# A change to a kernel

A Trainium2 kernel in raw Bass. Each change is traced through the code before it is run; then its result is given, and at the end why.

## The inputs

From the reference program:

~~~python
D_MODEL = 1024
BATCH = 1
SEQ = 256
DEPTH = 2
F32 = jnp.float32
GRID_W = 64
CTX_LEN = 256
N_MIXERS = 2
N_MLSTM_LAYERS = (DEPTH + 1) // 2
N_DIFF_LAYERS = DEPTH // 2
EPS = 1e-6
M_HEADS = 4
M_HEAD_DIM = D_MODEL // M_HEADS
M_CONV_W = 5
M_CHUNK = 64
M_GATES = 4 * M_HEADS
M_IN = 4 * D_MODEL + M_GATES
D_HEADS = 8
D_HEAD_DIM = D_MODEL // (2 * D_HEADS)
D_V_DIM = 2 * D_HEAD_DIM
D_IN = 3 * D_MODEL
Q_BLOCK = 128
ROPE_BASE = 10000.0
ROPE_FREQS = D_HEAD_DIM // 4
N_GROUPS = 4
EXPERTS_PER_GROUP = 8
N_EXPERTS = N_GROUPS * EXPERTS_PER_GROUP
TOP_K = 2
D_EXPERT = 512
MOE_BLOCK = 128
kernel_name = 'hybrid_mlstm_diffattn_hmoe'
_drawn_inputs = setup_inputs
def setup_inputs(seed: int = 0) -> dict:
    key = jax.random.key(seed)
    ks = jax.random.split(key, 32)
    nrm = lambda k, shape, s: s * jax.random.normal(k, shape, F32)
    d = D_MODEL
    f_bias = jnp.tile(jnp.linspace(3.0, 6.0, M_HEADS), 2)[None]
    return {
        'x': nrm(ks[0], (BATCH, SEQ, d), 1.0),
        'c': nrm(ks[1], (BATCH, d), 1.0),
        'ctx': nrm(ks[2], (BATCH, CTX_LEN, d), 1.0),
        'c_ctx': nrm(ks[3], (d,), 1.0),
        'ada_w': nrm(ks[4], (DEPTH, d, 6 * d), 0.5 * d ** -0.5),
        'ada_b': nrm(ks[5], (DEPTH, 6 * d), 0.02),
        'norm1_g': 1.0 + nrm(ks[6], (DEPTH, d), 0.1),
        'norm2_g': 1.0 + nrm(ks[7], (DEPTH, d), 0.1),
        'm_w_in': nrm(ks[8], (N_MLSTM_LAYERS, d, M_IN), d ** -0.5),
        'm_conv_w': nrm(ks[9], (N_MLSTM_LAYERS, M_CONV_W, 2 * d), M_CONV_W ** -0.5),
        'm_conv_b': nrm(ks[10], (N_MLSTM_LAYERS, 2 * d), 0.02),
        'm_gate_b': jnp.concatenate([nrm(ks[11], (N_MLSTM_LAYERS, 2 * M_HEADS), 0.1),
                                     f_bias + nrm(ks[12], (N_MLSTM_LAYERS, 2 * M_HEADS), 0.01)], axis=-1),
        'm_out_g': 1.0 + nrm(ks[13], (N_MLSTM_LAYERS, d), 0.1),
        'm_w_out': nrm(ks[14], (N_MLSTM_LAYERS, d, d), d ** -0.5),
        'd_w_in': nrm(ks[15], (N_DIFF_LAYERS, d, D_IN), d ** -0.5),
        'd_q_g': 1.0 + nrm(ks[16], (N_DIFF_LAYERS, D_HEAD_DIM), 0.1),
        'd_k_g': 1.0 + nrm(ks[17], (N_DIFF_LAYERS, D_HEAD_DIM), 0.1),
        'd_lq1': nrm(ks[18], (N_DIFF_LAYERS, D_HEAD_DIM), 0.1),
        'd_lk1': nrm(ks[19], (N_DIFF_LAYERS, D_HEAD_DIM), 0.1),
        'd_lq2': nrm(ks[20], (N_DIFF_LAYERS, D_HEAD_DIM), 0.1),
        'd_lk2': nrm(ks[21], (N_DIFF_LAYERS, D_HEAD_DIM), 0.1),
        'd_sub_g': 1.0 + nrm(ks[22], (N_DIFF_LAYERS, D_V_DIM), 0.1),
        'd_w_out': nrm(ks[23], (N_DIFF_LAYERS, d, d), d ** -0.5),
        'r_grp_w': nrm(ks[24], (DEPTH, d, N_GROUPS), d ** -0.5),
        'r_grp_b': nrm(ks[25], (DEPTH, N_GROUPS), 0.01),
        'r_exp_w': nrm(ks[26], (DEPTH, d, N_EXPERTS), d ** -0.5),
        'r_exp_b': nrm(ks[27], (DEPTH, N_EXPERTS), 0.01),
        'e_w_gu': nrm(ks[28], (DEPTH, N_EXPERTS, d, 2 * D_EXPERT), d ** -0.5),
        'e_w_dn': nrm(ks[29], (DEPTH, N_EXPERTS, D_EXPERT, d), D_EXPERT ** -0.5),
    }
def setup_inputs(seed=0):
    import zlib
    import numpy as np
    out = dict(_drawn_inputs(seed))
    spreads = {}
    factors = {'m_conv_b': 8.0,
     'd_q_g': 3.934,
     'd_k_g': 4.108,
     'd_lq2': 5.287,
     'd_lk2': 4.321,
     'd_sub_g': 2.981,
     'r_grp_b': 6.91,
     'r_exp_b': 5.373}
    for name, (base, spread) in spreads.items():
        noise = np.random.default_rng([zlib.crc32(name.encode()), seed]).standard_normal(out[name].shape)
        drawn = base * np.exp(spread * noise) if base else spread * noise
        out[name] = jnp.asarray(drawn.astype(out[name].dtype))
    for name, factor in factors.items():
        out[name] = (out[name] * factor).astype(out[name].dtype)
    return out
~~~

## The kernel

This version passes the check below. Parts that the changes do not touch are left out, as marked.

~~~python
import math
from contextlib import ExitStack
import concourse.bass as bass
from concourse import mybir
from concourse.alu_op_type import AluOpType as ALU
F32 = mybir.dt.float32
I32 = mybir.dt.int32
U32 = mybir.dt.uint32
ACT = mybir.ActivationFunctionType
AX_X = mybir.AxisListType.X
P = 128
D = 1024
KT = D // P
NCTX, NLAT = 256, 256
TOK = NCTX + NLAT
TILES = TOK // P
LAT = [2, 3]
ALL = [0, 1, 2, 3]
# ... lines 19 to 23 left out
DH, DDH, DDV = 8, 64, 128
LAMBDA_INIT = 0.8 - 0.6 * math.exp(-0.3)
NG, NPG = 4, 8
NE = NG * NPG
# ... lines 28 to 34 stand in the diff
W_AT = [2 * SLOT + WCH, 2 * SLOT + GU, 3 * SLOT]
X_AT = 3 * SLOT + WCH
ARENA = X_AT + TILES * D
NW = 3
STREAM = [("ada", 0, c) for c in range(4)]
# ... lines 40 to 47 left out
AT = {key: n for n, key in enumerate(STREAM)}
class Chain:
    def __init__(self, sem):
        self.sem, self.n = sem, 0
    def link(self, eng, ins):
        ins.then_inc(self.sem, 1)
        self.n += 1
        eng.wait_ge(self.sem, self.n)
def bc(ap, shape):
    return ap.to_broadcast(shape)
def hybrid_backbone(nc, x, c, ctx, c_ctx, ada_w, ada_b, norm1_g, norm2_g, m_w_in, m_conv_w,
                    m_conv_b, m_gate_b, m_out_g, m_w_out, d_w_in, d_q_g, d_k_g, d_lq1, d_lk1,
                    d_lq2, d_lk2, d_sub_g, d_w_out, r_grp_w, r_grp_b, r_exp_w, r_exp_b,
                    e_w_gu, e_w_dn, rope, out, debug=None):
    stack = ExitStack()
    sb = lambda name, shape, dt=F32: stack.enter_context(nc.sbuf_tensor(name, shape, dt))
    own = []
    def sem(name):
        if not own:
            return stack.enter_context(nc.semaphore(name))
        own[-1].append(nc.alloc_semaphore(name=name))
        return own[-1][-1]
# ... lines 70 to 76 left out
    arena = sb("arena", [P, ARENA])
    bank = [stack.enter_context(nc.psum_tensor(f"bank{i}", [P, HALF], F32)) for i in range(8)]
# ... lines 79 to 86 left out
    gu_w = [region(s * SLOT, KT, D) for s in range(3)]
    dn_w = [region(s * SLOT + GU, DE // P, D) for s in range(3)]
# ... lines 89 to 91 left out
    h2T = region(W_AT[2], KT, TOK)
    S1 = sb("S1", [P, 2, D])
    S2 = sb("S2", [P, 2, D + 16])
    MASK = sb("MASK", [P, 3, HALF])
    ident = sb("ident", [P, P])
    upto = sb("upto", [P, P])
    after = sb("after", [P, P])
    before = sb("before", [P, P])
    ones = sb("ones", [P, P])
    veca, vecb, vecc = (region(i * P, P) for i in range(3))
    rowv = region(3 * P, HALF)[0:1, :]
    vT = sb("vT", [P, 3, P])
    modT = sb("modT", [P, 2, 6 * KT, 2])
    rw = sb("rw", [P, KT, 64])
    rowb = sb("rowb", [P, HALF])
    sc = sb("sc", [P, KT, 32])
    small = sb("small", [P, 640])
# ... lines 109 to 120 stand in the diff
    N1G, N2G, CONVB, CONVW = 0, 16, 32, 48
# ... lines 122 to 129 stand in the diff
        kind, *at = STREAM[n]
        src = ada_w[at[0]] if kind == "ada" else WSRC[kind]
        src = src[:, at[-1] * HALF:(at[-1] + 1) * HALF].rearrange("(k p) n -> p k n", p=P)
        if n >= NW:
            eng.wait_ge(w_used, n - NW + 1)
        eng.dma_start(wch[n % NW], src).then_inc(w_loaded[n % NW], 16)
    def chunk(eng, n):
        eng.wait_ge(w_loaded[n % NW], 16 * (n // NW + 1))
        return wch[n % NW]
    def load_rw(eng, layer):
        with nc.allow_non_contiguous_dma(reason="narrow router weights"):
            eng.dma_start(rw[:, :, 0:NG], r_grp_w[layer].rearrange("(k p) n -> p k n", p=P)).then_inc(rw_loaded, 16)
            eng.dma_start(rw[:, :, NG:NG + NE], r_exp_w[layer].rearrange("(k p) n -> p k n", p=P)).then_inc(rw_loaded, 16)
    ada_mm, ada_cp, ada_tr, ada_out = sem("ada_mm"), sem("ada_cp"), sem("ada_tr"), sem("ada_out")
    adas = small[:, 384:640].rearrange("p (b n) -> p b n", b=2)
    ADA = [n for n, key in enumerate(STREAM) if key[0] == "ada"]
    def ada_multiply(pe, n):
# ... lines 147 to 150 left out
        for k in range(KT):
            for q in range(4):
                last = pe.matmul(bank[6][32 * q:32 * q + 32, 0:P], sc[:, k, :],
                                 w[:, k, q * P:(q + 1) * P], start=(k == 0), stop=(k == KT - 1),
                                 skip_group_check=True)
        last.then_inc(ada_mm, 1)
    def ada_turn(pe, n):
# ... lines 158 to 161 left out
        pe.transpose(bank[7][:, 0:P], adas[:, i % 2, :],
                     ident[:]).then_inc(ada_tr, 1)
# ... lines 164 to 170 left out
    def ada_finish(dve, n):
        i = ADA.index(n)
        _, layer, ci = STREAM[n]
        dve.wait_ge(ada_tr, i + 1)
        turned = bank[7][:, 0:P].rearrange("p (q s) -> p q s", q=4)
        bias = vT[:, 0, layer * 48 + ci * 4:layer * 48 + ci * 4 + 4].unsqueeze(2)
        dve.tensor_tensor(modT[:, layer, ci * 4:ci * 4 + 4, :], turned[:, :, 0:2], bc(bias, [P, 4, 2]),
                          ALU.add).then_inc(ada_out, 1)
    @phase
# ... lines 180 to 186 stand in the diff
                sp.dma_start(vecc[0:8, :], m_out_g[0].rearrange("(r p) -> r p", p=P)).then_inc(vec, 16)
                sp.dma_start(vecc[8:16, :], c[0].rearrange("(r p) -> r p", p=P)).then_inc(vec, 16)
                sp.dma_start(vecc[16:24, :], c_ctx.rearrange("(r p) -> r p", p=P)).then_inc(vec, 16)
                sp.dma_start(vecc[24:25, :], d_sub_g).then_inc(vec, 16)
                sp.dma_start(veca[0:96, :], ada_b.rearrange("l (r p) -> (l r) p", p=P)).then_inc(vec, 16)
                for n in range(7):
                    load_chunk(sp, n)
            @block.scalar
            def _(act):
# ... lines 196 to 199 left out
                parts = [(GATE_B, m_gate_b)]
                for layer in range(2):
                    parts += [(GRP + 36 * layer, r_grp_b[layer:layer + 1, :]), (GRP + 36 * layer + NG, r_exp_b[layer:layer + 1, :])]
                parts += [(QG, d_q_g), (KG, d_k_g), (LQ, d_lq1), (LQ + DDH, d_lk1), (LQ + 2 * DDH, d_lq2), (LQ + 3 * DDH, d_lk2)]
                for at, src in parts:
# ... lines 205 to 223 stand in the diff
                sel(ident[:], ones[:], ALU.is_equal, 1, -1, 0.0).then_inc(const, 1)
                sel(upto[:], ones[:], ALU.is_ge, -1, 1, 0.0).then_inc(const, 1)
                sel(after[:], ones[:], ALU.is_ge, 1, -1, 0.0).then_inc(const, 1)
                sel(before[:], ones[:], ALU.is_gt, -1, 1, 0.0).then_inc(const, 1)
# ... lines 228 to 231 left out
                pool.iota(iot[:, 0:NE], pattern=[[-1, NE]], base=NE, channel_multiplier=0).then_inc(const, 1)
                pool.iota(iot[:, NE:NE + NBMAX], pattern=[[B, NBMAX]], base=B, channel_multiplier=0).then_inc(const, 1)
            @block.vector
            def _(dve):
                dve.memset(eps[:], EPS).then_inc(scr, 1)
                dve.memset(sc[:], 0.0).then_inc(scr, 1)
                dve.memset(rw[:], 0.0).then_inc(scr, 1)
                dve.wait_ge(const, 12)
                dve.tensor_copy(iof[:, 0:NE + NBMAX], iot[:, 0:NE + NBMAX]).then_inc(scr, 1)
                dve.wait_ge(scr, 4)
                dve.wait_ge(vt_t, 3)
                dve.tensor_copy(vT[:, 0, 0:96], bank[0][:, 0:96]).then_inc(vt_r, 1)
                dve.tensor_copy(vT[:, 1, :], bank[0][:, 128:256]).then_inc(vt_r, 1)
                dve.tensor_copy(vT[:, 2, 0:25], bank[0][:, 256:281]).then_inc(vt_r, 1)
                dve.wait_ge(vt_t, 4)
                dve.tensor_copy(rowb[:, 0:NROW], bank[1][:, 0:NROW]).then_inc(rb, 1)
                for n in range(4):
                    ada_copy(dve, n)
                    ada_finish(dve, n)
            @block.tensor
            def _(pe):
                pe.wait_ge(const, 3)
                pe.wait_ge(vec, 16 * 9)
                pe.transpose(bank[0][:, 0:96], veca[0:96, :], ident[0:96, 0:96]).then_inc(vt_t, 1)
                pe.transpose(bank[0][:, 128:256], vecb[:], ident[:]).then_inc(vt_t, 1)
                pe.transpose(bank[0][:, 256:281], vecc[0:25, :], ident[0:25, 0:25]).then_inc(vt_t, 1)
                pe.wait_ge(rowl, 16 * 11)
                pe.matmul(bank[1][:, 0:NROW], ones[0:1, :], rowv[0:1, 0:NROW], start=True, stop=True).then_inc(vt_t, 1)
                pe.wait_ge(scr, 6)
                for n in range(4):
                    ada_multiply(pe, n)
                    ada_turn(pe, n)
                    pe.sem_inc(w_used, 1)
    @phase
    def norm(layer, which, tiles, dst, extra_sync=None):
# ... lines 267 to 272 left out
        sq, st, rs, a_, xn, tr, ev = (sem(f"norm{layer}{which}_{n}") for n in (
            "squares", "std", "rstd", "scale", "rows", "turned", "out"))
        with nc.Block() as block:
            @block.sync
            def _(sp):
                if extra_sync:
                    extra_sync(sp)
            @block.scalar
            def _(act):
                for i, t in enumerate(tiles):
                    if i:
                        act.wait_ge(sq, i)
                    act.activation(S2[:, 0, 0:D], X[:, t, :], ACT.Square, accum_out=ss[:, i:i + 1]).then_inc(sq, 1)
                act.wait_ge(sq, nt)
                act.activation(std[:, 0:nt], ss[:, 0:nt], ACT.Sqrt, bias=eps[:], scale=1.0 / D).then_inc(st, 1)
                act.wait_ge(a_, 1)
                for si in range(nt // 2):
                    s = tiles[2 * si] // 2
                    for k in (2, 3, 6, 7):
                        act.wait_ge(tr, KT * si + 2 * (k // 2) + 2)
                        act.activation(dst[:, k, 256 * s:256 * s + 256], bank[4 * si + k // 2][:, 256 * (k % 2):256 * (k % 2) + 256], ACT.Identity,
                                       bias=shift[:, k, s:s + 1], scale=A[:, k, s:s + 1]).then_inc(ev, 1)
            @block.vector
            def _(dve):
                dve.scalar_tensor_tensor(out=A, in0=scale, scalar=1.0, in1=bc(g, [P, KT, 2]), op0=ALU.add,
                                         op1=ALU.mult).then_inc(a_, 1)
# ... lines 299 to 301 left out
                dve.wait_ge(a_, 1)
                for si in range(nt // 2):
                    s = tiles[2 * si] // 2
                    if si:
                        dve.wait_ge(tr, KT * si)
                    for j in range(2):
                        i = 2 * si + j
                        dve.tensor_scalar(S1[:, j, :], X[:, tiles[i], :], rstd[:, i:i + 1], None, ALU.mult).then_inc(xn, 1)
                    for k in (0, 1, 4, 5):
                        dve.wait_ge(tr, KT * si + 2 * (k // 2) + 2)
                        dve.tensor_scalar(dst[:, k, 256 * s:256 * s + 256], bank[4 * si + k // 2][:, 256 * (k % 2):256 * (k % 2) + 256],
                                          A[:, k, s:s + 1], shift[:, k, s:s + 1], ALU.mult, ALU.add).then_inc(ev, 1)
            @block.tensor
            def _(pe):
                for si in range(nt // 2):
                    pe.wait_ge(xn, 2 * si + 2)
                    for k in range(KT):
                        for j in range(2):
                            last = pe.transpose(bank[4 * si + k // 2][:, (k % 2) * 256 + j * P:(k % 2) * 256 + (j + 1) * P],
                                                S1[:, j, k * P:(k + 1) * P], ident[:])
                        last.then_inc(tr, 1)
    qkT = region(SLOT, 2 * KT, TOK)
    V = region(SLOT + GU, TILES, D)
    O = region(GU, TILES, D)
# ... lines 326 to 328 left out
    def mlstm_project():
# ... lines 330 to 336 left out
        gmm, gdv, gac, fmm, done = (sem(f"gates_{n}") for n in ("mm", "vector", "scalar", "sums", "done"))
        unit, ev, padz, cv, si_, chain = (sem(f"mproj_{n}") for n in ("unit", "evacuated", "pads", "conv", "silu", "chain"))
        wg = sem("mproj_gate_w")
# ... lines 340 to 349 left out
        with nc.Block() as block:
            @block.sync
            def _(sp):
                with nc.allow_non_contiguous_dma(reason="narrow gate weights"):
                    sp.dma_start(rw[:, :, 0:16], m_w_in[0][:, 4 * D:4 * D + 16].rearrange("(k p) n -> p k n", p=P)).then_inc(wg, 16)
# ... lines 355 to 361 stand in the diff
                for t in ALL:
                    for k in range(KT):
                        last = pe.matmul(bank[3][:, 64 * t:64 * t + 64], hT[:, k, t * P:(t + 1) * P], rw[:, k, :],
                                         start=(k == 0), stop=(k == KT - 1))
# ... lines 366 to 385 left out
                for what, n in plan:
                    if what == "unit":
# ... lines 388 to 390 left out
                        if n == 1:
# ... lines 392 to 395 left out
                            pe.matmul(bank[4][:, 64:96], ones[:], flat, start=True, stop=True).then_inc(fmm, 1)
# ... lines 397 to 407 left out
            def _(act):
# ... lines 409 to 416 left out
                for u in range(NU):
# ... lines 418 to 429 left out
                    else:
                        j, z = u // 4 - 6, u % 4
                        act.activation(O[:, z, j * HALF:(j + 1) * HALF], bank[u % 3][:], ACT.Sigmoid).then_inc(ev, 1)
            @block.vector
            def _(dve):
# ... lines 435 to 439 left out
                dve.tensor_tensor(g16, gp[:, :, 0:16], bc(rowb[:, GATE_B:GATE_B + 16].unsqueeze(1), [P, TILES, 16]), ALU.add).then_inc(gdv, 1)
                dve.wait_ge(gdv, 1)
                f = g16[:, :, 8:16]
                dve.scalar_tensor_tensor(out=af, in0=f, scalar=-1.0, in1=f, op0=ALU.mult, op1=ALU.max).then_inc(gdv, 1)
# ... lines 444 to 460 left out
                def conv(m):
# ... lines 462 to 469 left out
                    dve.scalar_tensor_tensor(out=ac, in0=pd[:, :, 4:260], scalar=col(4), in1=ac, op0=ALU.mult, op1=ALU.add).then_inc(cv, 1)
# ... lines 471 to 491 left out
    def mlstm_attend():
# ... lines 493 to 503 left out
        gd = [small[:, a:a + 8] for a in (144, 152)]
        den = [small[:, a:a + 8] for a in (160, 168)]
        rr = [small[:, a:a + 8] for a in (176, 184)]
        ssq, std, rstd = small[:, 192:208], small[:, 208:224], small[:, 224:240]
        PT = [S1[:, b, 0:HALF] for b in range(2)]
        junk = [S1[:, b, HALF:HALF + 256] for b in range(2)]
# ... lines 510 to 516 stand in the diff
                    if h:
                        pe.wait_ge(aD, h)
                    for d in range(2):
                        for t in ALL:
                            last = pe.matmul(bank[d][:, t * P:(t + 1) * P], bc(ag[:, t, 4 * d + h:4 * d + h + 1], [P, P]),
                                             ident[:], start=True, stop=True)
# ... lines 523 to 564 left out
            def _(dve):
                ch = Chain(chain)
                def masked(h):
# ... lines 568 to 577 left out
                    dve.tensor_scalar(nM[h % 2], M[h % 2], -1.0, None, ALU.mult).then_inc(aM, 1)
# ... lines 579 to 581 left out
                def products(h):
# ... lines 583 to 597 left out
                    for t in ALL:
# ... lines 599 to 604 left out
                        dve.scalar_tensor_tensor(out=into, in0=part, scalar=r[:, 2 * t + o:2 * t + o + 1], in1=into,
                                                 op0=ALU.mult, op1=ALU.add).then_inc(pr, 1)
# ... lines 607 to 667 left out
    def output(layer, tiles, src, colv, wkey, prefetch):
# ... lines 669 to 674 left out
        with nc.Block() as block:
            @block.sync
            def _(sp):
                load_rw(sp, layer)
                prefetch(sp)
            @block.tensor
            def _(pe):
# ... lines 682 to 688 left out
                pe.wait_ge(ev, KT)
# ... lines 690 to 699 left out
            def _(act):
                gate_rows(None, act, layer, 2, streams, gm, ge)
                if layer:
                    act.wait_ge(cl, 1)
                for k in range(1, KT, 2):
                    act.wait_ge(tr, k + 1)
                    act.activation(rT[:, k, :], bank[(4 + k) % 8][:, 0:nt * P], ACT.Copy, scale=colv(k)).then_inc(ev, 1)
            @block.vector
            def _(dve):
                if layer:
                    dve.tensor_scalar(small[:, 28:29], vT[:, 2, SUBG:SUBG + 1], 1.0 - LAMBDA_INIT, None, ALU.mult).then_inc(cl, 1)
                    dve.wait_ge(cl, 1)
                for k in range(0, KT, 2):
                    dve.wait_ge(tr, k + 1)
                    dve.tensor_scalar(rT[:, k, :], bank[(4 + k) % 8][:, 0:nt * P], colv(k), None, ALU.mult).then_inc(ev, 1)
                dve.wait_ge(ge, 2 * len(streams))
                for j, t in enumerate(tiles):
                    for cc in range(2):
# ... lines 718 to 721 left out
                        dve.tensor_tensor(tmp[u % 2], bank[u % 8][:], G[:, t // 2, cc * HALF:(cc + 1) * HALF], ALU.mult).then_inc(yt, 1)
# ... lines 723 to 726 left out
    def route(layer, tiles):
# ... lines 728 to 739 left out
        ncol, nb, base = take(1), take(1), take(NE)
        key32 = iof[:, 0:NE]
        lgm, dv, ac, cn, pm, hb, nbd, tbm, tbd, pd, rt, re, chain = (sem(f"route{layer}_{n}") for n in (
            "logits", "vector", "scalar", "counts", "prefix", "rows_free", "blocks", "table_mm", "table", "pos",
            "row_turned", "row_ready", "chain"))
        sca = [sem(f"route{layer}_scattered{b}") for b in range(2)]
        with nc.Block() as block:
            @block.tensor
            def _(pe):
# ... lines 749 to 754 left out
                for j, t in enumerate(tiles):
                    for hf in range(2):
# ... lines 757 to 759 left out
                        for k in range(4):
                            last = pe.transpose(bank[4 + u % 4][:, k * P:(k + 1) * P], h2T[:, 4 * hf + k, t * P:(t + 1) * P], ident[:])
# ... lines 762 to 764 left out
                pe.matmul(bank[1][:, 0:nt * NE], before[:], flat, start=True, stop=True)
                pe.matmul(bank[1][:, 128:128 + nt * NE], ones[:], flat, start=True, stop=True)
                for j in range(nt):
# ... lines 768 to 776 stand in the diff
                act.activation(gx, gx, ACT.Exp).then_inc(ac, 1)
                for u in range(2 * nt):
                    act.wait_ge(rt, u + 1)
                    if u >= 4 and u % 2 == 0:
                        act.wait_ge(sca[(u // 2) % 2], 32 * (u // 4))
                    act.activation(S1[:, (u // 2) % 2, (u % 2) * HALF:(u % 2 + 1) * HALF], bank[4 + u % 4][:], ACT.Copy).then_inc(re, 1)
                    if u == 3 or (nt == 2 and u == 3):
                        act.wait_ge(dv, 2)
                        act.activation(e2, e2, ACT.Exp).then_inc(ac, 1)
            @block.vector
            def _(dve):
# ... lines 788 to 822 left out
                dve.tensor_copy(ncol[0:NE, :], bank[2][0:NE, 0:1]).then_inc(nbd, 1)
                dve.wait_ge(nbd, 1)
                dve.tensor_scalar(tmp[0:NE, 0, 0:NBMAX - 1], iof[0:NE, NE:NE + NBMAX - 1], ncol[0:NE, :], 1.0,
                                  ALU.is_lt, ALU.add, accum_out=nb[0:NE, :]).then_inc(nbd, 1)
                L(dve.tensor_copy(rk.rearrange("p t n -> p (t n)"), bank[1][:, 0:nt * NE]))
                L(dve.tensor_copy(tot.rearrange("p t n -> p (t n)"), bank[1][:, 128:128 + nt * NE]))
                for j in range(1, nt):
                    L(dve.tensor_tensor(rk[:, j, :], rk[:, j, :], tot[:, j - 1, :], ALU.add))
# ... lines 831 to 838 stand in the diff
                    L(dve.tensor_reduce(t2, tmp, AX_X, ALU.add))
                    dve.tensor_copy(pos[:, o, 0:nt], t2).then_inc(pd, 1)
                    dve.wait_ge(pd, o + 1)
            @block.gpsimd
            def _(pool):
                pool.wait_ge(pd, 2)
                for j in range(nt):
                    pool.wait_ge(re, 2 * j + 2)
                    for o in range(2):
                        pool.indirect_dma_start(
                            out=xs, out_offset=bass.IndirectOffsetOnAxis(ap=pos[:, o, j:j + 1].bitcast(U32), axis=0),
                            in_=S1[:, j % 2, :], in_offset=None).then_inc(sca[j % 2], 16)
# ... lines 851 to 863 stand in the diff
        xr = region(a0, 256)
        xT = region(a0 + 256, 256)
        sg, av, aT = (region(a0 + 512 + i * P, P) for i in range(3))
        yb = region(a0 + 1024, 256)
# ... lines 868 to 966 stand in the diff
        nt = len(tiles)
        streams = [0, 1] if nt == 4 else [1]
        Y = region(SLOT, 2 * nt, D)
        gm, ge, chain, xo, st = (sem(f"comb{layer}_{n}") for n in ("gate_mm", "gate", "chain", "added", "stored"))
        yl = [sem(f"comb{layer}_rows{j}") for j in range(nt)]
        with nc.Block() as block:
            @block.gpsimd
            def _(pool):
# ... lines 975 to 981 stand in the diff
                gate_rows(pe, None, layer, 5, streams, gm, ge)
            @block.scalar
            def _(act):
                gate_rows(None, act, layer, 5, streams, gm, ge)
            @block.vector
            def _(dve):
                ch = Chain(chain)
                dve.wait_ge(ge, 2 * len(streams))
                for j, t in enumerate(tiles):
                    dve.wait_ge(yl[j], 32)
                    a, b = Y[:, 2 * j, :], Y[:, 2 * j + 1, :]
                    ch.link(dve, dve.tensor_scalar(a, a, gat[:, 0, j:j + 1], None, ALU.mult))
                    ch.link(dve, dve.scalar_tensor_tensor(out=a, in0=b, scalar=gat[:, 1, j:j + 1], in1=a, op0=ALU.mult, op1=ALU.add))
                    ch.link(dve, dve.tensor_tensor(a, a, G[:, t // 2, :], ALU.mult))
                    dve.tensor_tensor(X[:, t, :], X[:, t, :], a, ALU.add).then_inc(xo, 1)
            @block.sync
            def _(sp):
                if extra_sync:
                    extra_sync(sp)
                if layer:
                    for j, t in enumerate(tiles):
                        sp.wait_ge(xo, j + 1)
                        sp.dma_start(out[0, (t - 2) * P:(t - 1) * P, :], X[:, t, :]).then_inc(st, 16)
                    sp.wait_ge(st, 16 * nt)
# ... lines 1006 to 1010 left out
    def diff_project():
# ... lines 1012 to 1018 left out
        unit, ev, rp, sqs, st, xo, tr, te, chain = (sem(f"dproj_{n}") for n in (
            "unit", "evacuated", "rope", "squares", "std", "rows", "turned", "columns", "chain"))
        units = []
        for cidx in (2, 3, 0, 1, 4, 5):
            kind = "qkv"[cidx // 2]
# ... lines 1024 to 1041 left out
        with nc.Block() as block:
            @block.sync
            def _(sp):
                sp.dma_start(cs, rope).then_inc(rp, 16)
                for n in range(AT[("d_in", 2)] + NW, AT[("d_out", 1)] + 1):
                    load_chunk(sp, n)
            @block.tensor
            def _(pe):
# ... lines 1050 to 1057 left out
                for what, n in plan:
                    if what == "unit":
                        cidx, kind, hf, t = units[n]
# ... lines 1061 to 1082 left out
            def _(act):
                def columns(n):
                    cidx, kind, hf, t = units[n]
                    act.wait_ge(tr, n + 1)
                    src = bank[5][:].rearrange("p (h n) -> p h n", h=4)
                    dst = kT[:, 4 * hf:4 * hf + 4, t * P:(t + 1) * P] if kind == "k" else qT[:, 4 * hf:4 * hf + 4, (t - 2) * P:(t - 1) * P]
                    act.activation(dst, src, ACT.Copy).then_inc(te, 1)
# ... lines 1090 to 1104 left out
            def _(dve):
# ... lines 1106 to 1117 left out
                def rows(n):
                    cidx, kind, hf, t = units[n]
# ... lines 1120 to 1147 left out
    def diff_attend():
# ... lines 1149 to 1157 left out
        with nc.Block() as block:
# ... lines 1159 to 1214 left out
            def _(dve):
                ch = Chain(chain)
                L = lambda ins: ch.link(dve, ins)
                for o in range(2):
                    a = LQ + 2 * DDH * o
                    dve.tensor_tensor_reduce(small[:, 320:384], rowb[:, a:a + DDH], rowb[:, a + DDH:a + 2 * DDH], 1.0, 0.0,
                                             ALU.mult, ALU.add, lamb[:, o:o + 1]).then_inc(lam_s, 1)
                    dve.wait_ge(lam_s, o + 1)
                def maxima(i):
# ... lines 1224 to 1226 left out
                    dve.tensor_scalar(stat[:, i, 0:2], stat[:, i, 4:6], -scale, None, ALU.mult).then_inc(mx, 2)
# ... lines 1228 to 1235 left out
                for i in range(16):
# ... lines 1237 to 1243 left out
                    dve.scalar_tensor_tensor(out=e1, in0=e1, scalar=stat[:, i, 7:8], in1=e0, op0=ALU.mult, op1=ALU.add).then_inc(pr, 1)
# ... lines 1245 to 1248 left out
                for j in range(2):
                    sq = S1[:, 0, :]
                    L(dve.tensor_tensor(sq, A1[:, j, :], A1[:, j, :], ALU.mult))
                    L(dve.tensor_reduce(ss[:, 8 * j:8 * j + 8], sq.rearrange("p (h n) -> p h n", h=8), AX_X, ALU.add))
                dve.tensor_copy(small[:, 104:105], eps[:]).then_inc(fin, 1)
                dve.wait_ge(fin, 2)
                L(dve.reciprocal(rstd, std))
# ... lines 1256 to 1295 stand in the diff
    stack.close()
_INS = ["x", "c", "ctx", "c_ctx", "ada_w", "ada_b", "norm1_g", "norm2_g", "m_w_in", "m_conv_w", "m_conv_b", "m_gate_b",
        "m_out_g", "m_w_out", "d_w_in", "d_q_g", "d_k_g", "d_lq1", "d_lk1", "d_lq2", "d_lk2", "d_sub_g", "d_w_out",
        "r_grp_w", "r_grp_b", "r_exp_w", "r_exp_b", "e_w_gu", "e_w_dn"]
_OUT = (1, NLAT, D)
# ... lines 1301 to 1328 left out
~~~

## The check

Each version is built for the chip and then run in the instruction-level simulator with its race detector on. The run must end, and the outputs must be finite and agree with the reference within bounds. A version can fail by a data race, a semaphore race, a deadlock, NaN or inf, wrong values, a read of memory that it has not written, or a refusal by the build. The simulator fills memory that was never written with NaN and refuses most reads of bytes that still belong to an earlier tile.

## Change 1, to the kernel above

~~~diff
--- before.py
+++ after.py
@@ -28,7 +28,8 @@
 DE = 512
 B = 32
 NBMAX = TOK // B
-XROWS = 3 * TOK
+TMAX = NE + 2 * TOK // B
+XROWS = (TMAX + 1) * B
 GU, DN = 8192, 4096
 SLOT = GU + DN
 WCH = 4096
@@ -109,12 +110,12 @@
     eps = sb("eps", [P, 1])
     iot = sb("iot", [P, 96], I32)
     iof = sb("iof", [P, 96])
-    tab = sb("tab", [1, 96], I32)
+    tab = sb("tab", [1, 2 * NE + 1], I32)
     pos = sb("pos", [P, 2, TILES], I32)
     gat = sb("gat", [P, 2, TILES])
     xs = nc.dram_tensor("xs", (XROWS, D), F32, kind="Internal").ap()
     ys = nc.dram_tensor("ys", (XROWS, D), F32, kind="Internal").ap()
-    tabd = nc.dram_tensor("tabd", (2, 96), I32, kind="Internal").ap()
+    tabd = nc.dram_tensor("tabd", (2, 2 * NE + 1), I32, kind="Internal").ap()
     G = S2[:, :, 0:D]
     GATE_B, GRP, QG, KG, LQ = 0, 16, 88, 152, 216
     NROW = LQ + 4 * DDH
@@ -122,8 +123,8 @@
     OUTG, CVEC, CCTX, SUBG = 0, 8, 16, 24
     w_loaded = [sem(f"w_loaded{s}") for s in range(NW)]
     w_used = sem("w_used")
-    gu_loaded = [sem(f"gu_loaded{s}") for s in range(3)]
-    dn_loaded = [sem(f"dn_loaded{s}") for s in range(3)]
+    gu_loaded = [[sem(f"gu_loaded{s}_{b}") for b in range(2)] for s in range(3)]
+    dn_loaded = [[sem(f"dn_loaded{s}_{b}") for b in range(2)] for s in range(3)]
     rw_loaded = sem("rw_loaded")
     WSRC = {"m_in": m_w_in[0], "m_out": m_w_out[0], "d_in": d_w_in[0], "d_out": d_w_out[0]}
     def load_chunk(eng, n):
@@ -180,7 +181,6 @@
     def setup():
         vec, rowl, xl, const, vt_t, vt_r, rb, scr = (sem(f"setup_{n}") for n in (
             "vec", "row", "x", "const", "turned", "columns", "rows", "silu"))
-        zero, zrow = sem("setup_zero"), sem("setup_zrow")
         with nc.Block() as block:
             @block.sync
             def _(sp):
@@ -205,19 +205,15 @@
                     act.dma_start(rowv[0:1, at:at + src.shape[1]], src).then_inc(rowl, 16)
                 act.dma_start(X[:, 0:2, :], ctx[0].rearrange("(t p) d -> p t d", p=P)).then_inc(xl, 16)
                 act.dma_start(X[:, 2:4, :], x[0].rearrange("(t p) d -> p t d", p=P)).then_inc(xl, 16)
-                act.wait_ge(zero, 1)
-                act.dma_start(xs[2 * TOK:2 * TOK + B, :], S1[0:B, 0, :]).then_inc(zrow, 16)
                 act.wait_ge(vt_r, 3)
                 act.activation(sc[:, :, 0], vT[:, 2, CCTX:CCTX + KT], ACT.Silu).then_inc(scr, 1)
                 act.activation(sc[:, :, 1], vT[:, 2, CVEC:CVEC + KT], ACT.Silu).then_inc(scr, 1)
                 act.wait_ge(rowl, 16 * len(parts))
                 act.wait_ge(xl, 32)
-                act.wait_ge(zrow, 16)
             @block.gpsimd
             def _(pool):
                 pool.memset(ones[:], 1.0).then_inc(const, 1)
                 pool.memset(MASK[:], 0.0).then_inc(const, 1)
-                pool.memset(S1[0:B, 0, :], 0.0).then_inc(zero, 1)
                 pool.wait_ge(const, 2)
                 sel = lambda o, i, op, cm, st, fill: pool.affine_select(
                     out=o, in_=i, compare_op=op, fill=fill, base=0, pattern=[[st, P]], channel_multiplier=cm)
@@ -355,7 +351,7 @@
                 for n in range(7, AT[("m_out", 1)] + 1):
                     load_chunk(sp, n)
                     if n == 12:
-                        sp.dma_start(gu_w[0], e_w_gu[0, 0].rearrange("(k p) n -> p k n", p=P)).then_inc(gu_loaded[0], 16)
+                        load_expert(sp, 0, 0, 0, 0, "g")
             @block.tensor
             def _(pe):
                 pe.wait_ge(wg, 16)
@@ -510,7 +506,19 @@
         ab, aD, aM, ex, gu_, s_mm, td, pr, tr, pt, pv, ro, sq, fin, chain = (sem(f"matt_{n}") for n in (
             "rows", "masked", "negmax", "exp", "guard", "scores", "products", "weights", "turned", "copied",
             "heads", "gated", "squares", "final", "chain"))
+        zero, filled = sem("matt_zero"), sem("matt_filled")
         with nc.Block() as block:
+            @block.gpsimd
+            def _(pool):
+                pool.memset(G[:, 0, :], 0.0).then_inc(zero, 1)
+            @block.sync
+            def _(sp):
+                sp.wait_ge(zero, 1)
+                for dram in (xs, ys):
+                    sp.dma_start(dram[0:TMAX * B, :].rearrange("(n p) d -> p n d", p=P),
+                                 bc(G[:, 0:1, :], [P, TMAX * B // P, D])).then_inc(filled, 16)
+                sp.dma_start(xs[TMAX * B:XROWS, :], G[0:B, 0, :]).then_inc(filled, 16)
+                sp.wait_ge(filled, 48)
             @block.tensor
             def _(pe):
                 def rows(h):
@@ -768,9 +776,9 @@
                     last = pe.matmul(bank[2][0:NE, 0:P], cnt[:, j, :], ones[:], start=(j == 0), stop=(j == nt - 1))
                 last.then_inc(pm, 1)
                 pe.wait_ge(nbd, 2)
-                pe.matmul(bank[3][:, 0:NE], bc(ncol[0:NE, :], [NE, P]), before[0:NE, 0:NE], start=True, stop=True)
-                pe.matmul(bank[3][:, NE:2 * NE], bc(nb[0:NE, :], [NE, P]), ident[0:NE, 0:NE], start=True, stop=True)
-                pe.matmul(bank[3][:, 2 * NE:3 * NE], bc(nb[0:NE, :], [NE, P]), before[0:NE, 0:NE], start=True, stop=True).then_inc(tbm, 1)
+                pe.matmul(bank[3][:, 0:NE], bc(nb[0:NE, :], [NE, P]), ident[0:NE, 0:NE], start=True, stop=True)
+                pe.matmul(bank[3][:, NE:2 * NE], bc(nb[0:NE, :], [NE, P]), before[0:NE, 0:NE], start=True, stop=True)
+                pe.matmul(bank[3][:, 2 * NE:2 * NE + 1], bc(nb[0:NE, :], [NE, P]), ones[0:NE, 0:1], start=True, stop=True).then_inc(tbm, 1)
             @block.scalar
             def _(act):
                 act.wait_ge(dv, 1)
@@ -831,8 +839,8 @@
                     if j + 1 < nt:
                         L(dve.tensor_tensor(tot[:, j, :], tot[:, j, :], tot[:, j - 1, :], ALU.add))
                 dve.wait_ge(tbm, 1)
-                dve.tensor_copy(tab[0:1, :], bank[3][0:1, 0:96]).then_inc(tbd, 1)
-                L(dve.tensor_copy(base, bank[3][:, 0:NE]))
+                dve.tensor_copy(tab[0:1, :], bank[3][0:1, 0:2 * NE + 1]).then_inc(tbd, 1)
+                L(dve.tensor_scalar(base, bank[3][:, NE:2 * NE], float(B), None, ALU.mult))
                 L(dve.tensor_tensor(rk, rk, bc(base.unsqueeze(1), [P, nt, NE]), ALU.add))
                 for o, oh in enumerate((oh1, oh2)):
                     L(dve.tensor_tensor(tmp, rk, oh, ALU.mult))
@@ -851,13 +859,21 @@
                 for b in range(2):
                     pool.wait_ge(sca[b], 16 * nt)
     N_OF = [len(range(s, NE, 3)) for s in range(3)]
-    def load_expert(eng, layer, e, s, parts="gd"):
+    def load_expert(eng, layer, e, s, i, parts="gd"):
         gsrc = e_w_gu[layer].rearrange("e (k p) n -> p e k n", p=P)
         dsrc = e_w_dn[layer].rearrange("e (k p) n -> p e k n", p=P)
         if "g" in parts:
-            eng.dma_start(gu_w[s].unsqueeze(1), gsrc[:, bass.ds(e, 1), :, :]).then_inc(gu_loaded[s], 16)
+            for piece in range(4):
+                if piece >= 2:
+                    eng.wait_ge(gu_loaded[s][piece % 2], 32 * i + 16)
+                ks = slice(2 * piece, 2 * piece + 2)
+                eng.dma_start(gu_w[s][:, ks, :].unsqueeze(1), gsrc[:, bass.ds(e, 1), ks, :]).then_inc(gu_loaded[s][piece % 2], 16)
         if "d" in parts:
-            eng.dma_start(dn_w[s].unsqueeze(1), dsrc[:, bass.ds(e, 1), :, :]).then_inc(dn_loaded[s], 16)
+            for piece in range(2):
+                if "g" in parts:
+                    eng.wait_ge(gu_loaded[s][piece], 32 * (i + 1))
+                ks = slice(2 * piece, 2 * piece + 2)
+                eng.dma_start(dn_w[s][:, ks, :].unsqueeze(1), dsrc[:, bass.ds(e, 1), ks, :]).then_inc(dn_loaded[s][piece], 16)
     @phase
     def experts(layer, prefetch):
         a0 = W_AT[2]
@@ -868,99 +884,108 @@
         xl, xt_t, xt_c, gu_mm, si_, a_, at_t, at_c, dn_mm, yc, yst = (sem(f"moe{layer}_{n}") for n in (
             "rows", "rows_turned", "columns", "gate_up", "silu", "hidden", "hidden_turned", "hidden_columns",
             "down", "copied", "stored"))
-        row = lambda n, e: tab[0:1, bass.ds(e + n * NE, 1)]
-        quarters = lambda dram, r0: dram[bass.ds(r0, B), :].rearrange("t (c n) -> c t n", c=4)
-        def over_experts(eng, body):
-            with eng.Fori(0, NE // 3) as i:
-                for s in range(3):
-                    body(i * 3 + s, s, i)
-            for s in range(NE % 3):
-                body(NE // 3 * 3 + s, s, NE // 3)
-        def blocks(eng, e, body, rows=False):
-            nb = eng.value_load(row(1, e), min_val=1, max_val=NBMAX)
-            t0 = eng.value_load(row(2, e), min_val=0, max_val=NE + 2 * NBMAX)
-            r0 = eng.value_load(row(0, e), min_val=0, max_val=2 * TOK) if rows else None
-            with eng.Fori(0, nb) as j:
-                body(t0 + j, (r0 + j * B) if rows else None)
+        quarters = lambda dram, t: dram[bass.ds(t * B, B), :].rearrange("t (c n) -> c t n", c=4)
+        before_layer = [layer * n for n in N_OF]
+        def blocks_of(eng, e):
+            return (eng.value_load(tab[0:1, bass.ds(e, 1)], min_val=1, max_val=NBMAX),
+                    eng.value_load(tab[0:1, bass.ds(e + NE, 1)], min_val=0, max_val=TMAX - 1))
+        def total(eng):
+            return eng.value_load(tab[0:1, 2 * NE:2 * NE + 1], min_val=NE, max_val=TMAX)
         with nc.Block() as block:
             @block.sync
             def _(sp):
                 def refill(e, s, i):
-                    nb = sp.value_load(row(1, e - 3), min_val=1, max_val=NBMAX)
-                    t0 = sp.value_load(row(2, e - 3), min_val=0, max_val=NE + 2 * NBMAX)
+                    nb, t0 = blocks_of(sp, e - 3)
                     sp.wait_ge(gu_mm, t0 + nb)
-                    load_expert(sp, layer, e, s, "g")
+                    load_expert(sp, layer, e, s, i + before_layer[s], "g")
+                    for piece in range(2):
+                        sp.wait_ge(gu_loaded[s][piece], (i + before_layer[s] + 1) * 32)
                     sp.wait_ge(dn_mm, t0 + nb)
-                    load_expert(sp, layer, e, s, "d")
+                    load_expert(sp, layer, e, s, i + before_layer[s], "d")
                 with sp.Fori(1, NE // 3) as i:
                     for s in range(3):
                         refill(i * 3 + s, s, i)
                 for s in range(NE % 3):
                     refill(NE // 3 * 3 + s, s, NE // 3)
-                prefetch(sp, gu_mm, dn_mm, row)
+                prefetch(sp, dn_mm, blocks_of)
             @block.gpsimd
             def _(pool):
-                def load(t, r0):
-                    pool.wait_ge(xt_c, t + 1)
-                    pool.dma_start(xr, quarters(xs, r0)).then_inc(xl, 16)
-                over_experts(pool, lambda e, s, i: blocks(pool, e, load, rows=True))
+                def load(t):
+                    pool.dma_start(xr, quarters(xs, t)).then_inc(xl, 16)
+                n = total(pool)
+                load(0)
+                with pool.Fori(1, n + 1) as t:
+                    pool.wait_ge(xt_t, t)
+                    load(t)
+                pool.wait_ge(xl, (n + 1) * 16)
             @block.tensor
             def _(pe):
+                def turn_rows(t):
+                    pe.wait_ge(xl, (t + 1) * 16)
+                    for hf in range(2):
+                        last = pe.transpose(bank[0][:, hf * P:(hf + 1) * P], xr[:, hf * P:(hf + 1) * P], ident[:])
+                    last.then_inc(xt_t, 1)
+                def one_block(t, s, i):
+                    pe.wait_ge(xt_c, t + 1)
+                    for b in range(2):
+                        pe.wait_ge(gu_loaded[s][b], (i + 1) * 32)
+                    for k in range(KT):
+                        w = gu_w[s][:, k, :].rearrange("p (h n) -> p h n", h=2)
+                        lhs = xT[:, (k % 2) * P + (k // 2) * B:(k % 2) * P + (k // 2) * B + B]
+                        for q in range(4):
+                            last = pe.matmul(bank[1][32 * q:32 * q + 32, 0:256], lhs, w[:, :, q * P:(q + 1) * P],
+                                             start=(k == 0), stop=(k == KT - 1), skip_group_check=True)
+                    last.then_inc(gu_mm, 1)
+                    turn_rows(t + 1)
+                    pe.wait_ge(a_, t + 1)
+                    pe.transpose(bank[2][:, 0:P], av, ident[:]).then_inc(at_t, 1)
+                    pe.wait_ge(at_c, t + 1)
+                    for b in range(2):
+                        pe.wait_ge(dn_loaded[s][b], (i + 1) * 16)
+                    pe.wait_ge(yc, t + 1)
+                    for f in range(DE // P):
+                        for q in range(4):
+                            last = pe.matmul(bank[3][32 * q:32 * q + 32, 0:256], aT[:, f * B:(f + 1) * B],
+                                             dn_w[s][:, f, q * 256:(q + 1) * 256], start=(f == 0), stop=(f == DE // P - 1),
+                                             skip_group_check=True)
+                    last.then_inc(dn_mm, 1)
                 def expert(e, s, i):
-                    def body(t, _):
-                        pe.wait_ge(xl, (t + 1) * 16)
-                        for hf in range(2):
-                            last = pe.transpose(bank[0][:, hf * P:(hf + 1) * P], xr[:, hf * P:(hf + 1) * P], ident[:])
-                        last.then_inc(xt_t, 1)
-                        pe.wait_ge(xt_c, t + 2)
-                        pe.wait_ge(gu_loaded[s], (i + 1 + layer * N_OF[s]) * 16)
-                        for k in range(KT):
-                            w = gu_w[s][:, k, :].rearrange("p (h n) -> p h n", h=2)
-                            lhs = xT[:, (k % 2) * P + (k // 2) * B:(k % 2) * P + (k // 2) * B + B]
-                            for q in range(4):
-                                last = pe.matmul(bank[1][32 * q:32 * q + 32, 0:256], lhs, w[:, :, q * P:(q + 1) * P],
-                                                 start=(k == 0), stop=(k == KT - 1), skip_group_check=True)
-                        last.then_inc(gu_mm, 1)
-                        pe.wait_ge(a_, t + 1)
-                        pe.transpose(bank[2][:, 0:P], av, ident[:]).then_inc(at_t, 1)
-                        pe.wait_ge(at_c, t + 1)
-                        pe.wait_ge(dn_loaded[s], (i + 1 + layer * N_OF[s]) * 16)
-                        pe.wait_ge(yc, t + 1)
-                        for f in range(DE // P):
-                            for q in range(4):
-                                last = pe.matmul(bank[3][32 * q:32 * q + 32, 0:256], aT[:, f * B:(f + 1) * B],
-                                                 dn_w[s][:, f, q * 256:(q + 1) * 256], start=(f == 0), stop=(f == DE // P - 1),
-                                                 skip_group_check=True)
-                        last.then_inc(dn_mm, 1)
-                    blocks(pe, e, body)
-                over_experts(pe, expert)
+                    nb, t0 = blocks_of(pe, e)
+                    with pe.Fori(0, nb) as j:
+                        one_block(t0 + j, s, i + before_layer[s])
+                turn_rows(0)
+                with pe.Fori(0, NE // 3) as i:
+                    for s in range(3):
+                        expert(i * 3 + s, s, i)
+                for s in range(NE % 3):
+                    expert(NE // 3 * 3 + s, s, NE // 3)
             @block.vector
             def _(dve):
-                dve.memset(xT, 0.0).then_inc(xt_c, 1)
-                def body(t, _):
+                def columns(t):
                     dve.wait_ge(xt_t, t + 1)
                     dve.tensor_copy(xT, bank[0][:, 0:256]).then_inc(xt_c, 1)
+                n = total(dve)
+                columns(0)
+                with dve.Fori(0, n) as t:
                     dve.wait_ge(si_, t + 1)
                     dve.tensor_tensor(av, sg, bank[1][:, P:2 * P], ALU.mult).then_inc(a_, 1)
+                    columns(t + 1)
                     dve.wait_ge(at_t, t + 1)
                     dve.tensor_copy(aT, bank[2][:, 0:P]).then_inc(at_c, 1)
-                over_experts(dve, lambda e, s, i: blocks(dve, e, body))
             @block.scalar
             def _(act):
                 act.activation(yb[:, 0:1], eps[:], ACT.Copy).then_inc(yc, 1)
                 act.dma_start(tabd[layer:layer + 1, :], tab[0:1, :]).then_inc(yst, 16)
-                def body(t, r0):
+                n = total(act)
+                with act.Fori(0, n) as t:
                     act.wait_ge(gu_mm, t + 1)
                     act.activation(sg, bank[1][:, 0:P], ACT.Silu).then_inc(si_, 1)
                     act.wait_ge(dn_mm, t + 1)
                     act.wait_ge(yst, (t + 1) * 16)
                     act.activation(yb, bank[3][:, 0:256], ACT.Copy).then_inc(yc, 1)
                     act.wait_ge(yc, t + 2)
-                    act.dma_start(quarters(ys, r0), yb).then_inc(yst, 16)
-                over_experts(act, lambda e, s, i: blocks(act, e, body, rows=True))
-                nb = act.value_load(row(1, NE - 1), min_val=1, max_val=NBMAX)
-                t0 = act.value_load(row(2, NE - 1), min_val=0, max_val=NE + 2 * NBMAX)
-                act.wait_ge(yst, (t0 + nb + 1) * 16)
+                    act.dma_start(quarters(ys, t), yb).then_inc(yst, 16)
+                act.wait_ge(yst, (n + 1) * 16)
                 act.activation(sg[:, 0:1], eps[:], ACT.Copy).then_inc(yc, 1)
     @phase
     def combine(layer, tiles, extra_sync=None):
@@ -975,7 +1000,7 @@
                 for j in range(nt):
                     for o in range(2):
                         pool.indirect_dma_start(
-                            out=Y[:, 2 * j + o, :], out_offset=None, in_=ys[0:2 * TOK, :],
+                            out=Y[:, 2 * j + o, :], out_offset=None, in_=ys[0:TMAX * B, :],
                             in_offset=bass.IndirectOffsetOnAxis(ap=pos[:, o, j:j + 1].bitcast(U32), axis=0)).then_inc(yl[j], 16)
             @block.tensor
             def _(pe):
@@ -1256,40 +1281,35 @@
                 for j in range(2):
                     v = A1[:, j, :].rearrange("p (h n) -> p h n", h=8)
                     L(dve.tensor_tensor(v, v, bc(rstd[:, 8 * j:8 * j + 8].unsqueeze(2), [P, 8, DDV]), ALU.mult))
-    def prefetch0(sp):
-        load_expert(sp, 0, 1, 1)
-    def after_out0(sp):
-        load_expert(sp, 0, 0, 0, "d")
-    def prefetch1(sp):
-        load_expert(sp, 1, 1, 1) if False else None
+    def under_output0(sp):
+        load_expert(sp, 0, 1, 1, 0)
+    def under_norm0(sp):
+        load_expert(sp, 0, 0, 0, 0, "d")
+        load_expert(sp, 0, 2, 2, 0)
+    def next_layer(sp, dn_mm, blocks_of):
+        nb, t0 = blocks_of(sp, NE - 2)
+        sp.wait_ge(dn_mm, t0 + nb)
+        load_expert(sp, 1, 0, 0, N_OF[0])
+    def first_chunks(sp):
+        for n in range(AT[("d_in", 2)], AT[("d_in", 2)] + NW):
+            load_chunk(sp, n)
+    def under_norm1(sp):
+        load_expert(sp, 1, 1, 1, N_OF[1])
+        load_expert(sp, 1, 2, 2, N_OF[2])
     setup()
     norm(0, 0, ALL, hT)
     mlstm_project()
     mlstm_attend()
-    output(0, ALL, O, lambda k: vT[:, 2, OUTG + k:OUTG + k + 1], "m_out", prefetch0)
-    def rest0(sp):
-        load_expert(sp, 0, 0, 0, "d")
-        load_expert(sp, 0, 2, 2)
-    norm(0, 1, ALL, h2T, rest0)
+    output(0, ALL, O, lambda k: vT[:, 2, OUTG + k:OUTG + k + 1], "m_out", under_output0)
+    norm(0, 1, ALL, h2T, under_norm0)
     route(0, ALL)
-    def next_layer(sp, gu_mm, dn_mm, row):
-        nb = sp.value_load(row(1, NE - 2), min_val=1, max_val=NBMAX)
-        t0 = sp.value_load(row(2, NE - 2), min_val=0, max_val=NE + 2 * NBMAX)
-        sp.wait_ge(dn_mm, t0 + nb)
-        load_expert(sp, 1, 0, 0)
     experts(0, next_layer)
-    def first_chunks(sp):
-        for n in range(AT[("d_in", 2)], AT[("d_in", 2)] + NW):
-            load_chunk(sp, n)
     combine(0, ALL, first_chunks)
     norm(1, 0, ALL, hT)
     diff_project()
     diff_attend()
     output(1, LAT, A1, lambda k: small[:, 28:29], "d_out", lambda sp: None)
-    def rest1(sp):
-        load_expert(sp, 1, 1, 1)
-        load_expert(sp, 1, 2, 2)
-    norm(1, 1, LAT, h2T, rest1)
+    norm(1, 1, LAT, h2T, under_norm1)
     route(1, LAT)
     experts(1, lambda *a: None)
     combine(1, LAT)
~~~

### Trace

1. The diff, hunk by hunk.
 - Constants: new `TMAX`; `XROWS` becomes `(TMAX + 1) * B`.
 - `tab` and `tabd` go from 96 to 65 columns.
 - `gu_loaded` and `dn_loaded` become 3x2 semaphores.
 - `setup`: the zero memset of S1, its DMA into `xs` and both waits go.
 - `mlstm_project`: the expert 0 load becomes `load_expert(sp, 0, 0, 0, 0, "g")`.
 - `mlstm_attend`: a memset of `G[:, 0, :]` and three fill DMAs, with `zero` and `filled`.
 - `route`: three matmuls to bank 3, the copy to `tab`, and `base`.
 - `load_expert`: pieces with waits.
 - `experts`: flat loops, with rows of block t+1 turned during block t.
 - `combine`: gather source `ys[0:TMAX * B]`.
 - Tail: prefetch functions renamed, with counts.

2. Sizes. TMAX = 32 + 1024/32 = 64 and XROWS = 65*32 = 2080. Block counts are max(1, ceil(n/32)). Their sum is at most 32 + 31 = 63 for 1024 assignments, and fewer in layer 1. Positions are below 63*32 = 2016, inside both `xs` and `ys[0:2048]`. The declared ranges allow n = 64, whose extra load ends at row 2080, exactly XROWS.

3. Route tables. The first matmul gives nb[e] in columns 0..31. The second gives the exclusive prefix sum through `before` in 32..63, and the third gives the total in column 64 through `ones[0:NE, 0:1]`. Do three `start=True` writes in one bank hurt? The Trainium skill's PSUM page says such a start clears bits, not data. None of the three accumulates afterwards, so the values stand. `tbm` rides on the last one. The copy takes 2*NE+1 = 65 columns, which matches `tab` and `tabd`. `base` is the prefix times 32.0, read from PSUM by the vector engine in fp32, which is legal. Rows for expert e thus start at t0*32, the place where `quarters(xs, t)` reads block t.

4. Setup. The removed memset incremented `zero`, not `const`, so `const` still reaches its 12. `ones` and `MASK` still give 2 before `wait_ge(const, 2)`. No printed line reads the S1 zeros except the removed DMA.

5. Who writes padding rows of `xs`? In attend, pool zeros G's first half and increments `zero`; sync waits for 1. Two DMAs cover rows 0..2047 of `xs` and `ys`: "(n p) d -> p n d" has shape [128, 16, 1024], and the source is a step-0 broadcast of the same shape. The third covers 2048..2079 from 32 partitions. The only count awaited on `filled` is 48, the full sum. Layer 1 finds finite leftovers in padding rows, and their outputs are never gathered.

6. Does another access in attend use S2 while pool writes it? The printed buffers there are PT and junk in S1, and statistics in `small`. The buffer declarations at 493 to 503 and the scalar and vector bodies are partly left out, so this cannot be decided beyond the printed lines. The printed ones show no conflict. G is next used for gates in `output`, after the block that ends with `wait_ge(filled, 48)`.

7. `load_expert` with i = 0: pieces 0 and 1 bring semaphores [s][0] and [s][1] to 16. Piece 2 waits for 16 on [s][0] and brings it to 32; piece 3 does the same on [s][1]. Two transfers never fill one semaphore together. The skill's DMA page warns of exactly that sharing. For i = 5 the waits are 176 and the ends 192.
 The next piece 0 needs the previous 32*(i+1) observed. `refill` waits for it explicitly, and the "d" part of a "gd" load does too. Expert 0's split load lacks that wait, but `refill` of expert 3 waits on `gu_mm`, which follows PE's waits for 32. For `dn`, each semaphore gets one 16 per load, and `dn_mm` orders the next.

8. Counts per slot. N_OF = [11, 11, 10]. Layer 0 slot 0 takes experts 0, 3, ..., 30. `next_layer` loads with i = 11: piece 2 waits for 368, and PE in layer 1 at i = 0 waits for 12*32 = 384 and 12*16 = 192. Slot 2 starts layer 1 at 10, so PE waits for 352 and 176. In the remainder loop i = 10, s = 0 and 1; layer 1 waits for (10+11+1)*32 = 704, the sum of 22 loads. All agree.
 `next_layer` waits for `dn_mm` through expert 30, slot 0's last user. Destinations and phases of the other prefetches match the old functions.

9. The flat loops, first trip. Pool loads block 0, so `xl` = 16. PE turns it and `xt_t` = 1. Vector runs `columns(0)` and `xt_c` = 1, so xT is written before its first read although the memset is gone. Pool at t = 1 waits `xt_t` 1, so xr has been consumed, then loads block 1. PE multiplies, `gu_mm` = 1, then `turn_rows(1)` waits `xl` 32.
 Could turning block 1 overwrite bank 0 while vector copies it? PE has passed `xt_c` 1, so no. Could `columns(1)` overwrite xT under the matmuls? It waits `xt_t` 2, and vector already saw `si_` 1, which follows `gu_mm` 1. Closed twice.

10. Middle trip, t = 20. Bank 1 is rewritten only after PE passed `a_` 20 in block 19, and that follows `si_` 20, so both readers are done. `av` is rewritten after vector passed `at_t` 20. Bank 2 is guarded by `at_c` 20. aT is rewritten after `at_t` 21, behind the down matmuls of block 19, and the skill's TensorE page states that matmuls complete in program order. Bank 3 is guarded by `yc` 21, and yb by `yst` 21*16. sg is rewritten after `dn_mm` 20, which follows `a_` 20.

11. Last trip, n = 40. PE at t = 39 turns block 40 and needs `xl` 656; pool has issued loads 0..40, 41 in all. Vector's `columns(40)` waits `xt_t` 41, which PE gives before waiting `a_` 40. Vector gave `a_` 40 earlier in its order, so there is no cycle. Pool's final wait is 41*16. Scalar ends at (40+1)*16, counting the tabd store plus 40 stores. PE's per-expert t0+j runs 0..39 contiguously, matching the flat counters.

12. Does `refill` block itself? It waits for its own gu DMAs before `dn_mm`, and those DMAs depend on nothing else. The expert 0 load in `mlstm_project` likewise waits only for its own transfers before the next chunks.

13. Weighing. No printed line gives a fault. The riskiest new access is the early turn of block t+1 into bank 0 and xT, closed by `pe.wait_ge(xt_c, t + 1)` and by `dve.wait_ge(xt_t, t + 1)` in `columns`. What remains is S2 use in left-out attend lines, which would be a data race, and builder handling of `32 * i` or `n + 1` as expressions. The forecast is a pass.

Verdict before the run: it passes the check (chance of passing: 77 in 100).

### Result

The version passed the check.

## Why change 1 passed

A near version failed with a data race:

~~~text
RaceCondition: Single-core race (core 0)
WRITE(arena) without proper synchronization with prior op READ(arena) which is PE instruction #3613, but this WRITE is only synchronized with PE instructions through #3563.
Prior Instruction I-3953 :  PE Matmult wait:S[moe0_rows]>=R[PE_tmp_3950] out=[dt.float32@bank0_set:[[512, 128], [1, 128]]] in=[dt.float32@ident_set:[[128, 128], [1, 128]], dt.float32@arena_set+36864:[[45056, 128], [1, 128]]] start_tensor_calc=True stop_tensor_calc=True is_transpose=True tile_size=(128, 128) tile_position=(0, 0) 
Current Instruction I-3447 :  PL Memset wait:S[moe0_rows]>=R[Pool_tmp_3444] out=[dt.float32@arena_set+36864:[[45056, 128], [1, 1]]] mode=Const constant=0 
~~~

From that version to this one:

~~~diff
--- before.py
+++ after.py
@@ -919,5 +919,4 @@
                     load(t)
                 pool.wait_ge(xl, (n + 1) * 16)
-                pool.memset(xr[:, 0:1], 0.0)
             @block.tensor
             def _(pe):
~~~

The easiest place to break is the reuse of `xr`, which holds block t+1 while block t is multiplied. The gpsimd loop does `pool.wait_ge(xt_t, t)` before `load(t)`, so the transposes of block t-1 have read `xr` before it is overwritten. With n = 40 the last such wait is 40, which covers blocks 0 to 39. PE still turns block 40 after `pe.wait_ge(xl, (t + 1) * 16)` reaches 656. The closing `pool.wait_ge(xl, (n + 1) * 16)` waits for the same 656, so it proves that the load landed, not that PE read it. The passing version writes nothing to `xr` on Pool after that wait.

The near version does: `pool.memset(xr[:, 0:1], 0.0)`. The message names this pair: I-3447 writes column 0 at arena offset 36864, which is 3 * SLOT, the start of `xr`. I-3953 is the `hf = 0` transpose reading 128 columns there. Both wait on `moe0_rows`, and the write is synchronized with PE only through #3563, before #3613.

The deciding rule is in the message: a write must be ordered behind an earlier read. On Pool the code supplies no `xt_t` wait for n + 1; only the vector engine waits for that count, in `columns(n)`. The extra block is turned but never multiplied, so by the code the race would not reach an output (not run).

On a chip. No chip run of this version is shown, and a pass in the simulator leaves that open.

The trace in hindsight. The forecast was right. Step 9 decided it: `xr` is reloaded only after `xt_t`, and `xT` and bank 0 are guarded in both directions. Step 11 has the right end counts, 41 loads and 656, but does not remark that Pool never waits for the transposes of block n, the spot where the near version fails. Step 6 rested on left-out lines of `mlstm_attend`; the pass settles, for the simulator's race detector, that the zeros written to `G[:, 0, :]` meet no unordered access there. The pass also settles step 13's doubt about `32 * i` and `n + 1` as expressions: the build takes them.

To carry over. When a load loop runs one block ahead, check at its tail that any new write to the staging buffer is ordered behind the reader's last read, for example by a wait for the reader's semaphore at its last count. The load's own completion semaphore shows that the data landed, not that the reader has read it.
